# A change to a kernel

A Trainium2 kernel in Tile. Each change is traced through the code before it is run; then its result is given, and at the end why.

## The inputs

From the reference program:

~~~python
D_MODEL = 2048
BATCH = 1
SEQ = 256
DEPTH = 1
D_CONV = D_MODEL // 2
CONV_WIDTH = 3
N_HEADS = 16
N_KV_HEADS = 4
HEAD_DIM = 64
D_ATTN = N_HEADS * HEAD_DIM
D_KV = N_KV_HEADS * HEAD_DIM
WINDOW = 128
BLOCK = 128
ROPE_THETA = 10000.0
N_BRANCH = 2
D_FF = 5632
EPS = 1e-6
SPLIT_SIZES = (D_CONV, D_CONV, D_CONV, D_ATTN, D_KV, D_KV, D_MODEL, D_MODEL)
SPLIT_POINTS = tuple(int(p) for p in np.cumsum(SPLIT_SIZES)[:-1])
D_IN_PROJ = int(sum(SPLIT_SIZES))
kernel_name = "hybrid_gated_shortconv_swa_convffn"
_drawn_inputs = setup_inputs
def setup_inputs(seed: int = 0) -> dict:
    key = jax.random.key(seed)
    ks = jax.random.split(key, 16)
    f32 = jnp.float32
    def nrm(k, shape, fan_in):
        return jax.random.normal(k, shape, f32) * (fan_in ** -0.5)
    x = jax.random.normal(ks[0], (BATCH, SEQ, D_MODEL), f32)
    return {
        "x": x,
        "norm_mix_g": 1.0 + 0.02 * jax.random.normal(ks[1], (DEPTH, D_MODEL), f32),
        "w_in": nrm(ks[2], (DEPTH, D_MODEL, D_IN_PROJ), D_MODEL),
        "b_gate": 0.02 * jax.random.normal(ks[3], (DEPTH, N_BRANCH * D_MODEL), f32),
        "conv_a_w": nrm(ks[4], (DEPTH, CONV_WIDTH, D_CONV), CONV_WIDTH),
        "w_out_a": nrm(ks[5], (DEPTH, D_CONV, D_MODEL), D_CONV),
        "sink_logits": 0.5 * jax.random.normal(ks[6], (DEPTH, N_HEADS), f32),
        "w_o_attn": nrm(ks[7], (DEPTH, D_ATTN, D_MODEL), D_ATTN),
        "w_mix_out": nrm(ks[8], (DEPTH, D_MODEL, D_MODEL), D_MODEL),
        "norm_ffn_g": 1.0 + 0.02 * jax.random.normal(ks[9], (DEPTH, D_MODEL), f32),
        "ffn_w_up": nrm(ks[10], (DEPTH, D_MODEL, 2 * D_FF), D_MODEL),
        "ffn_conv_w": nrm(ks[11], (DEPTH, CONV_WIDTH, 2 * D_FF), CONV_WIDTH),
        "ffn_conv_b": 0.02 * jax.random.normal(ks[12], (DEPTH, 2 * D_FF), f32),
        "ffn_w_down": nrm(ks[13], (DEPTH, D_FF, D_MODEL), D_FF),
        "norm_final_g": 1.0 + 0.02 * jax.random.normal(ks[14], (D_MODEL,), f32),
    }
def setup_inputs(seed=0):
    import zlib
    import numpy as np
    out = dict(_drawn_inputs(seed))
    spreads = {}
    factors = {'norm_mix_g': 2.88,
     'b_gate': 8.0,
     'sink_logits': 64.0,
     'norm_ffn_g': 12.908,
     'ffn_conv_b': 13.439,
     'norm_final_g': 7.759}
    for name, (base, spread) in spreads.items():
        noise = np.random.default_rng([zlib.crc32(name.encode()), seed]).standard_normal(out[name].shape)
        drawn = base * np.exp(spread * noise) if base else spread * noise
        out[name] = __import__('jax').numpy.asarray(drawn.astype(out[name].dtype))
    for name, factor in factors.items():
        out[name] = (out[name] * factor).astype(out[name].dtype)
    return out
~~~

## The kernel

This version passes the check below.

~~~python
from contextlib import ExitStack
import concourse.bass as bass
import concourse.tile as tile
from concourse import mybir
from concourse._compat import with_exitstack
F32 = mybir.dt.float32
F32R = mybir.dt.float32r
AF = mybir.ActivationFunctionType
ALU = mybir.AluOpType
AX = mybir.AxisListType
PSUM = bass.MemoryType.PSUM
P = 128
D = 2048
T = 256
KT = D // P
D_CONV = 1024
HEADS = 16
HD = 64
D_FF = 5632
FT = D_FF // P
EPS = 1e-6
WINDOW = 128
THETA = 10000.0
CH = 8
WIDE = 6
V_GFFN = 0
V_GFIN = V_GFFN + KT
V_BGATE = V_GFIN + KT
V_CONVA = V_BGATE + 2 * KT
V_FCW = V_CONVA + 3 * 8
V_FCB = V_FCW + 3 * 2 * FT
V_SINK = V_FCB + 2 * FT
V_END = V_SINK + HEADS
C_COS = 0
C_SIN = C_COS + T
C_MASK = C_SIN + T
C_ID = C_MASK + T
C_END = C_ID + P
PAIRS = [(t, 4 + t) for t in range(4)] + [(8 + t, 12 + t) for t in range(4)]
@with_exitstack
def hybrid_block_kernel(ctx: ExitStack, tc: tile.TileContext, xT, w_wide, w_in, w_oa, w_o, w_mix, w_up, w_dn, vec, cst, out):
    nc = tc.nc
    ctx.enter_context(tc.manual_schedule())
    cpool = ctx.enter_context(tc.tile_pool(name="cpool", bufs=1))
    wpool = ctx.enter_context(tc.tile_pool(name="wpool", bufs=4))
    spool = ctx.enter_context(tc.tile_pool(name="spool", bufs=2))
    lin = ctx.enter_context(tc.tile_pool(name="lin", bufs=4, space=PSUM))
    aps = ctx.enter_context(tc.tile_pool(name="aps", bufs=1, space=PSUM))
    xg = cpool.tile([P, KT + KT * T], F32, tag="x", name="x")
    x = xg[:, KT:].rearrange("p (k t) -> p k t", t=T)
    vt = cpool.tile([P, V_END], F32, tag="vt", name="vt")
    ct = cpool.tile([P, C_END], F32, tag="ct", name="ct")
    ones = cpool.tile([P, P], F32, tag="ones", name="ones")
    eps = cpool.tile([P, 1], F32, tag="eps", name="eps")
    nsink = cpool.tile([P, HEADS], F32, tag="nsink", name="nsink")
    ident = ct[:, C_ID : C_ID + P]
    def col(i):
        return vt[:, i : i + 1]
    def by_half(a):
        return a.rearrange("p (s h t) -> p h s t", s=2, h=2)
    box = {}
    def lazy(key, make):
        if key not in box:
            box[key] = make()
        return box[key]
    due, active = [], []
    now, count = [0], [0]
    def at(n, fn):
        due.append((n, count[0], fn))
        count[0] += 1
    def later(n, fn):
        at(now[0] + n, fn)
    def begin(fn, *args):
        g = fn(*args)
        if hasattr(g, "send") and next(g, 0) != 0:
            active.append(g)
    def step():
        for g in list(active):
            if next(g, 0) == 0:
                active.remove(g)
    def finish():
        while active:
            step()
    def run_due():
        step()
        while True:
            ready = sorted(d for d in due if d[0] <= now[0])
            if not ready:
                return
            due.remove(ready[0])
            begin(ready[0][2])
    FETCH, HI, LO = 6, 3, 2
    bank_tags = {}
    def run(groups):
        chunks = []
        for size, jobs, wide in groups:
            n = jobs[0][1]
            if wide:
                w, pre = wide
                for k in range(n):
                    stage = lambda s, k=k, pre=pre: pre(s, k)
                    chunks.append((w[k], [(job, k) for job in jobs], stage))
                continue
            for k0 in range(0, n, size):
                k1 = min(n, k0 + size)
                for job in jobs:
                    chunks.append((job[0][:, k0:k1, :], [(job, k) for k in range(k0, k1)], None))
        raws, his, los, banks = {}, {}, {}, {}
        def pieces(c):
            n = len(chunks[c][1])
            return ((0, 2), (2, n)) if c == 0 else ((0, n),)
        def fetch(c):
            w, blocks, pre = chunks[c]
            if pre is not None:
                pre(0)
            raws[c] = wpool.tile([P, CH, P], F32, tag="raw", name="raw", bufs=5)
            nc.sync.dma_start(raws[c][:, : len(blocks), :], w)
        def high(c):
            _, blocks, pre = chunks[c]
            if pre is not None:
                pre(1)
            (_, _, _, _, *halves), k0 = blocks[0]
            if halves:
                last = lazy("last", lambda: cpool.tile([P, FT, P], F32R, tag="B", name="last"))
                his[c] = last[:, k0 : k0 + len(blocks), :]
            else:
                his[c] = wpool.tile([P, CH, P], F32R, tag="whi", name="whi")
            for a, b in pieces(c):
                nc.scalar.copy(his[c][:, a:b, :], raws[c][:, a:b, :])
        def low(c):
            _, blocks, pre = chunks[c]
            if pre is not None:
                pre(2)
            los[c] = wpool.tile([P, CH, P], F32R, tag="wlo", name="wlo", bufs=3)
            raw = raws.pop(c)
            for a, b in pieces(c):
                nc.vector.tensor_tensor(los[c][:, a:b, :], raw[:, a:b, :], his[c][:, a:b, :], op=ALU.subtract)
        nxt = 0
        for c, (_, blocks, _) in enumerate(chunks):
            while nxt <= c + FETCH:
                for fn, i in ((fetch, nxt), (high, nxt - FETCH + HI), (low, nxt - FETCH + LO)):
                    if 0 <= i < len(chunks):
                        fn(i)
                nxt += 1
            hi, lo = his.pop(c), los.pop(c)
            ended = []
            for i, (job, k) in enumerate(blocks):
                _, n, rhs, epi, *halves = job
                if k == 0:
                    tag = bank_tags.get(id(job))
                    pool = aps if tag else lin
                    banks[id(job)] = pool.tile([P, 2 * T], F32, tag=tag or "ps", name="ps")
                ps = banks[id(job)]
                a, last = rhs(k), k == n - 1
                if not last and not (halves and k):
                    nc.tensor.matmul(ps, hi[:, i, :], a, start=k == 0, stop=False)
                nc.tensor.matmul(ps[:, 0:T], lo[:, i, :], a[:, 0:T], start=False, stop=False)
                if halves and k:
                    nc.tensor.matmul(by_half(ps)[:, 0], hi[:, i, :], by_half(a)[:, 0], start=False, stop=last)
                elif last:
                    nc.tensor.matmul(ps, hi[:, i, :], a, start=False, stop=True)
                if last:
                    ended.append(job)
            now[0] += 1
            run_due()
            for job in ended:
                begin(job[3], banks.pop(id(job)))
        finish()
    def split(dst, src):
        nc.scalar.copy(dst[:, 0:T], src)
        yield 1
        nc.vector.tensor_tensor(dst[:, T : 2 * T], src, dst[:, 0:T], op=ALU.subtract)
    def gsplit_hi(dst, src, g):
        nc.scalar.mul(dst[:, 0:T], src, g)
    def gsplit_lo(dst, src, g):
        nc.vector.scalar_tensor_tensor(dst[:, T : 2 * T], src, g, dst[:, 0:T], op0=ALU.mult, op1=ALU.subtract)
    def total(ps, dst=None):
        b = spool.tile([P, T], F32, tag="evb", name="evb")
        nc.scalar.copy(b, ps[:, T : 2 * T])
        yield 1
        if dst is None:
            dst = spool.tile([P, T], F32, tag="evt", name="evt")
        nc.vector.tensor_tensor(dst, ps[:, 0:T], b, op=ALU.add)
        return dst
    rr = {}
    def inv_rms(parts, r, tag="tp"):
        n = r.shape[-1]
        acc = aps.tile([P, 2 * T], F32, tag=tag, name="nps")[:, 0:n]
        for i, a in enumerate(parts):
            nc.tensor.matmul(acc, ones, a, start=i == 0, stop=i == len(parts) - 1)
        yield 1
        r0 = spool.tile([P, T], F32, tag="sq", name="r0")[:, 0:n]
        nc.scalar.activation(r0, acc, AF.Ln, bias=eps)
        v = spool.tile([P, T], F32, tag="evt", name="nv")[:, 0:n]
        nc.vector.tensor_scalar(v, acc, EPS, None, op0=ALU.add)
        nc.scalar.activation(r0, r0, AF.Exp, scale=-0.5)
        yield 1
        t = spool.tile([P, T], F32, tag="evs", name="nt")[:, 0:n]
        nc.vector.tensor_tensor(t, r0, r0, op=ALU.mult)
        nc.vector.scalar_tensor_tensor(t, t, -0.5, v, op0=ALU.mult, op1=ALU.mult)
        nc.vector.scalar_tensor_tensor(r, t, 1.5, r0, op0=ALU.add, op1=ALU.mult)
    def new_r(name):
        rr["r"] = cpool.tile([P, T], F32, tag="r", name=name)
        return rr["r"]
    def conv3(dst, src, w0, w1, w2, bias):
        if bias is None:
            nc.scalar.mul(dst, src, w1)
        else:
            nc.scalar.activation(dst, src, AF.Identity, bias=bias, scale=w1)
        yield 1
        nc.vector.scalar_tensor_tensor(dst[:, 1:T], src[:, 0 : T - 1], w0, dst[:, 1:T], op0=ALU.mult, op1=ALU.add)
        nc.vector.scalar_tensor_tensor(
            dst[:, 0 : T - 1], src[:, 1:T], w2, dst[:, 0 : T - 1], op0=ALU.mult, op1=ALU.add
        )
    def sumsq(k, src, acc):
        sq = spool.tile([P, T], F32, tag="sq", name="sq") if k else acc
        nc.gpsimd.tensor_tensor(sq, src, src, op=ALU.mult)
        if k:
            nc.gpsimd.tensor_tensor(acc, acc, sq, op=ALU.add)
    nc.vector.memset(ones, 1.0 / D)
    nc.vector.memset(eps, EPS)
    nc.scalar.preload_act_table_set("natural_log_exp_and_others")
    xs = cpool.tile([P, KT, 2 * T], F32R, tag="A", name="xs")
    warm = aps.tile([P, 2 * T], F32, tag="tp", name="warm")
    for _ in range(10):
        nc.tensor.matmul(warm[:, 0:P], ones, ones, start=True, stop=True)
    sq1 = cpool.tile([P, KT, T], F32, tag="B", name="sq1")
    x_pieces = {0: (0, 1), 1: (1, 2), 2: (2, 4), 4: (4, 6), 6: (6, 8), 8: (8, 12), 12: (12, 16)}
    def pre_x(stage, k):
        if stage == 0:
            if k in x_pieces:
                a, b = x_pieces[k]
                cols = slice(KT + a * T if a else 0, KT + b * T)
                nc.sync.dma_start(xg[:, cols], xT[:, cols])
            if k == KT - 1:
                nc.sync.dma_start(ct, cst)
                nc.sync.dma_start(vt, vec)
        elif stage == 1:
            gsplit_hi(xs[:, k, :], x[:, k, :], xg[:, k : k + 1])
            q = {5: 0, 9: 4, 13: 8, 15: 12}.get(k)
            if q is not None:
                nc.scalar.square(sq1[:, q : q + 4, :], x[:, q : q + 4, :])
        else:
            gsplit_lo(xs[:, k, :], x[:, k, :], xg[:, k : k + 1])
            q = {11: 4, 14: 8}.get(k)
            if q is not None:
                nc.vector.tensor_tensor(sq1[:, 0:4, :], sq1[:, 0:4, :], sq1[:, q : q + 4, :], op=ALU.add)
    cs = {}
    def r1():
        nc.vector.tensor_tensor(sq1[:, 0:4, :], sq1[:, 0:4, :], sq1[:, 12:16, :], op=ALU.add)
        for n in (2, 1):
            nc.vector.tensor_tensor(sq1[:, 0:n, :], sq1[:, 0:n, :], sq1[:, n : 2 * n, :], op=ALU.add)
        yield 1
        yield 1
        yield from inv_rms([sq1[:, 0, :]], new_r("r1"))
        for name, c in (("cos", C_COS), ("sin", C_SIN)):
            cs[name] = ct[:, c : c + T]
            nc.vector.tensor_tensor(cs[name], cs[name], rr["r"], op=ALU.mult)
        nc.vector.tensor_scalar(nsink, vt[:, V_SINK : V_SINK + HEADS], -1.0, None, op0=ALU.mult)
    p0 = ctx.enter_context(ExitStack())
    def scaled(ps, dst=None):
        t = yield from total(ps)
        if dst is None:
            dst = spool.tile([P, T], F32, tag="evs", name="evs")
        nc.vector.tensor_tensor(dst, t, rr["r"], op=ALU.mult)
        return dst
    p1 = p0.enter_context(tc.tile_pool(name="p1", bufs=1))
    qs = p1.tile([P, 4, 2, 2, T], F32R, tag="qs", name="qs")
    kh = p1.tile([P, 2, 2, T], F32R, tag="kh", name="kh")
    kl = p1.tile([P, 2, 2, T], F32R, tag="kl", name="kl")
    vtok = p1.tile([P, 2, T], F32, tag="vtok", name="vtok")
    def rope(raw):
        yield 1
        rot = p1.tile([P, 2, T], F32, tag="rot", name="rot")
        rcos = p1.tile([P, 2, T], F32, tag="rcos", name="rcos")
        for s, d in ((32, 0), (0, 32), (96, 64), (64, 96)):
            nc.sync.dma_start(rot[d : d + 32], raw[s : s + 32])
        for i in range(2):
            nc.vector.tensor_tensor(rcos[:, i, :], raw[:, i, :], cs["cos"], op=ALU.mult)
        yield 1
        yield 1
        two = p1.tile([P, 2, 2, T], F32, tag="two", name="two")
        for i in range(2):
            nc.vector.tensor_tensor(rot[:, i, :], rot[:, i, :], cs["sin"], op=ALU.mult)
        for e in range(2):
            h = slice(64 * e, 64 * e + 64)
            nc.vector.tensor_tensor(two[h, e], rcos[h], rot[h], op=ALU.add)
        yield 1
        for e in range(2):
            nc.sync.dma_start(two[64 - 64 * e : 128 - 64 * e, e], two[64 * e : 64 * e + 64, e])
        yield 1
        yield 1
        return two
    def rope_k(raw):
        two = yield from rope(raw)
        nc.scalar.copy(kh, two)
        yield 1
        nc.vector.tensor_tensor(kl, two, kh, op=ALU.subtract)
    def rope_q(raw, t):
        two = yield from rope(raw)
        q = qs[:, t // 2]
        nc.scalar.copy(q, two)
        yield 1
        for e in range(2):
            h = slice(64 - 64 * e, 128 - 64 * e)
            nc.vector.tensor_tensor(q[h, e], two[h, e], q[h, e], op=ALU.subtract)
    def epi_qk(i, ps):
        if i % 2 == 0:
            box["qk"] = p1.tile([P, 2, T], F32, tag="qkraw", name="qkraw", bufs=2)
        raw = box["qk"]
        yield from total(ps, raw[:, i % 2, :])
        if i == 1:
            yield from rope_k(raw)
        elif i % 2 == 1:
            yield from rope_q(raw, i - 3)
    def epi_v(i, ps):
        v = p1.tile([P, T], F32, tag="vraw", name="vraw", bufs=2)
        yield from scaled(ps, v)
        yield 1
        yield 1
        tp = aps.tile([P, 2, T], F32, tag="tp", name="vtp")
        for b in range(2):
            nc.tensor.transpose(tp[:, b, 0:P], v[:, b * P : (b + 1) * P], ident)
        yield 1
        nc.scalar.copy(vtok[:, :, i * P : (i + 1) * P], tp[:, :, 0:P])
    probs = {}
    mask = ct[:, C_MASK : C_MASK + T]
    def att_scores(t, e):
        kv = t // 4
        sc = aps.tile([P, 2, T], F32, tag=f"s{e}", name=f"s{e}")
        for n in range(2):
            q = qs[:, t // 2, e, t % 2, n * P : (n + 1) * P]
            nc.tensor.matmul(sc[:, n, :], q, kh[:, e, kv, :], start=True, stop=False)
            nc.tensor.matmul(sc[:, n, :], q, kl[:, e, kv, :], start=False, stop=True)
        h = PAIRS[t][e]
        sink, ns = col(V_SINK + h), nsink[:, h : h + 1]
        flat = sc.rearrange("p n t -> p (n t)")
        nc.vector.tensor_tensor(flat[:, P : 3 * P], flat[:, P : 3 * P], mask, op=ALU.add)
        st = p1.tile([P, 8], F32, tag="st", name="st", bufs=4)
        mx, nm, den, es = (st[:, 2 * i : 2 * i + 2] for i in range(4))
        nc.vector.tensor_reduce(mx, sc, axis=AX.X, op=ALU.max, negate=True)
        nc.vector.tensor_scalar(nm, mx, HD**-0.5, ns, op0=ALU.mult, op1=ALU.min)
        yield 1
        p = p1.tile([P, 2, T], F32, tag="p", name="p", bufs=3)
        for n in range(2):
            nc.scalar.activation(
                p[:, n, :], sc[:, n, :], AF.Exp, bias=nm[:, n : n + 1], scale=HD**-0.5, accum_out=den[:, n : n + 1]
            )
        nc.scalar.activation(es, nm, AF.Exp, bias=sink)
        yield 1
        nc.vector.tensor_tensor(den, den, es, op=ALU.add)
        nc.vector.reciprocal(den, den)
        for n in range(2):
            nc.vector.tensor_scalar(p[:, n, :], p[:, n, :], den[:, n : n + 1], None, op0=ALU.mult)
        probs[t, e] = p
    def att_turn(t, e):
        p = probs.pop((t, e))
        tp = aps.tile([P, 2, T], F32, tag="tp", name="ptp")
        for b in range(2):
            for n in range(2):
                nc.tensor.transpose(tp[:, b, n * P : (n + 1) * P], p[:, n, b * P : (b + 1) * P], ident)
        yield 1
        pT = p1.tile([P, 2, T], F32, tag="pT", name="pT", bufs=2)
        nc.scalar.copy(pT, tp)
        probs[t, e] = pT
    def att_out(t):
        kv = t // 4
        o = aps.tile([P, 2 * T], F32, tag="av", name="av")
        pT = [probs.pop((t, e)) for e in range(2)]
        for b in range(2):
            for e in range(2):
                v0 = 128 * kv + 64 * e
                nc.tensor.matmul(
                    o[64 * e : 64 * e + 64, 0:T], vtok[:, b, v0 : v0 + HD], pT[e][:, b, :], start=b == 0, stop=b == 1
                )
        yield 1
        yield from split(box["B"][:, 8 + t, :], o[:, 0:T])
    conv = {}
    def epi_conv(j, what, ps):
        z = p1.tile([P, T], F32, tag="cvz", name=f"cv{what}", bufs=4)
        conv[what] = z
        yield from scaled(ps, z)
        if what == "v":
            u = conv["c"]
            nc.vector.tensor_tensor(u, u, z, op=ALU.mult)
            yield 1
            y = p1.tile([P, T], F32, tag="cvz", name="cvy", bufs=4)
            conv["y"] = y
            yield from conv3(y, u, col(V_CONVA + j), col(V_CONVA + 8 + j), col(V_CONVA + 16 + j), None)
        elif what == "b":
            y = conv["y"]
            nc.vector.tensor_tensor(y, y, z, op=ALU.mult)
            yield 1
            yield from split(box["B"][:, j, :], y)
    xr = lambda k: xs[:, k, :]
    def start_b():
        box["B"] = cpool.tile([P, 16, 2 * T], F32R, tag="B", name="ya_att")
    def after(n, epi):
        def go(ps):
            for _ in range(n):
                yield 1
            yield from epi(ps)
        return go
    def qk(i):
        return lambda ps: epi_qk(i, ps)
    def cv(j, what):
        return lambda ps: epi_conv(j, what, ps)
    first = [
        (None, KT, xr, qk(0)),
        (None, KT, xr, qk(1)),
        (None, KT, xr, after(1, lambda ps: epi_v(0, ps))),
        (None, KT, xr, after(1, lambda ps: epi_v(1, ps))),
        (None, KT, xr, after(2, cv(0, "c"))),
        (None, KT, xr, after(3, cv(0, "v"))),
    ]
    assert len(first) == WIDE
    for job, tag in zip(first[3:], ("s0", "s1", "av")):
        bank_tags[id(job)] = tag
    at(14, r1)
    groups = [(None, first, (w_wide, pre_x))]
    def single(w, n, rhs, epi, size=CH):
        return (size, [(w, n, rhs, epi)], None)
    rest = [qk(2 + i) for i in range(8)] + [cv(0, "b")] + [cv(j, what) for j in range(1, 8) for what in "cvb"]
    for i, epi in enumerate(rest):
        groups.append(single(w_in[i], KT, xr, epi))
    at(20, start_b)
    for t in range(8):
        for n, fn in (
            (0, lambda t=t: att_scores(t, 0)),
            (3, lambda t=t: att_scores(t, 1)),
            (5, lambda t=t: att_turn(t, 0)),
            (8, lambda t=t: att_turn(t, 1)),
            (10, lambda t=t: att_out(t)),
        ):
            at(29 + 21 * t // 4 + n, fn)
    def start_gates():
        p0.close()
        p1b = p0.enter_context(tc.tile_pool(name="p1b", bufs=1))
        return p1b.tile([P, 2 * KT, T], F32, tag="gates", name="gates")
    def epi_gate(i, ps):
        z = yield from scaled(ps)
        yield 1
        gates = lazy("gates", start_gates)
        nc.scalar.activation(gates[:, i, :], z, AF.Sigmoid, bias=col(V_BGATE + i))
    def epi_ya(m, ps):
        t = yield from total(ps)
        gates = box["gates"]
        nc.vector.tensor_tensor(gates[:, m, :], gates[:, m, :], t, op=ALU.mult)
    merged = lambda: lazy("m", lambda: cpool.tile([P, KT, 2 * T], F32R, tag="A", name="ms"))
    hsplit = lambda: lazy("h", lambda: cpool.tile([P, KT, 2 * T], F32R, tag="B", name="hs"))
    def epi_yb(m, ps):
        gates = box["gates"]
        t = yield from total(ps)
        nc.vector.tensor_tensor(t, t, gates[:, KT + m, :], op=ALU.mult)
        nc.vector.tensor_tensor(t, t, gates[:, m, :], op=ALU.add)
        yield 1
        yield from split(merged()[:, m, :], t)
    acc2 = spool.tile([P, T], F32, tag="acc", name="acc2", bufs=1)
    def epi_mix(m, ps):
        yield 1
        for i in range(2):
            nc.vector.tensor_tensor(x[:, m, :], x[:, m, :], ps[:, i * T : i * T + T], op=ALU.add)
        yield 1
        gsplit_hi(hsplit()[:, m, :], x[:, m, :], col(V_GFFN + m))
        sumsq(m, x[:, m, :], acc2)
        if m == KT - 1:
            later(3, r2)
        yield 1
        gsplit_lo(hsplit()[:, m, :], x[:, m, :], col(V_GFFN + m))
    for i in range(2 * KT):
        groups.append(single(w_in[len(rest) + i], KT, xr, lambda ps, i=i: epi_gate(i, ps)))
    for m in range(KT):
        groups.append(single(w_oa[m], 8, lambda k: box["B"][:, k, :], lambda ps, m=m: epi_ya(m, ps)))
        groups.append(single(w_o[m], 8, lambda k: box["B"][:, 8 + k, :], lambda ps, m=m: epi_yb(m, ps)))
    def outer_first(jobs, n):
        groups.append((4, jobs[:n], None))
        groups.extend((CH, [job], None) for job in jobs[n:])
    outer_first([(w_mix[m], KT, lambda k: merged()[:, k, :], lambda ps, m=m: epi_mix(m, ps)) for m in range(KT)], 3)
    def start_ffn():
        p0.close()
        box["p2"] = p0.enter_context(tc.tile_pool(name="p2", bufs=1))
        actA = cpool.tile([P, KT, 2 * T], F32R, tag="A", name="actA")
        actC = box["p2"].tile([P, FT - KT, 2 * T], F32R, tag="actC", name="actC")
        return actA, actC
    def act(k):
        actA, actC = box["act"]
        return actA[:, k, :] if k < KT else actC[:, k - KT, :]
    half = {}
    def r2():
        yield from inv_rms([acc2], new_r("r2"))
    def epi_up(i, which, ps):
        c = i + which * FT
        t = yield from scaled(ps)
        yield 1
        lazy("act", start_ffn)
        p2 = box["p2"]
        y = p2.tile([P, T], F32, tag=f"up{which}", name=f"up{which}", bufs=2)
        yield from conv3(y, t, col(V_FCW + c), col(V_FCW + 2 * FT + c), col(V_FCW + 4 * FT + c), col(V_FCB + c))
        if which == 0:
            yield 1
            s = p2.tile([P, T], F32, tag="sg", name="sg", bufs=2)
            half[i] = s
            nc.scalar.activation(s, y, AF.Sigmoid)
            yield 1
            nc.vector.tensor_tensor(s, s, y, op=ALU.mult)
        else:
            s = half.pop(i)
            nc.vector.tensor_tensor(s, s, y, op=ALU.mult)
            yield 1
            yield from split(act(i), s)
    def epi_dn(m, ps):
        yield 1
        if m == 0:
            box["acc3"] = spool.tile([P, T], F32, tag="acc", name="acc3", bufs=1)
            nc.scalar.preload_act_table_set("natural_log_exp_and_others")
        h = x[:, m, :]
        for i in range(2):
            nc.vector.tensor_tensor(h, h, ps[:, i * T : i * T + T], op=ALU.add)
        sumsq(m, h, box["acc3"])
        nc.scalar.mul(h, h, col(V_GFIN + m))
    def finale(ps):
        m, H = KT - 1, T // 2
        r, acc, hi = new_r("r3"), box["acc3"], box["last"]
        more = lin.tile([P, 2 * T], F32, tag="ps", name="more")[:, 0:T]
        def second(a, b):
            for k in range(a, b):
                nc.tensor.matmul(more, hi[:, k, :], by_half(act(k))[:, 1], start=k == 1, stop=k == FT - 1)
        def add(h, part):
            nc.vector.tensor_tensor(h, h, part, op=ALU.add)
        for half in range(2):
            cols = slice(half * H, half * H + H)
            h = x[:, m, cols]
            if half == 0:
                add(h, by_half(ps)[:, 0, 0])
                add(h, by_half(ps)[:, 0, 1])
                second(1, 16)
            else:
                add(h, more[:, 0:H])
                add(h, more[:, H : 2 * H])
            sq = spool.tile([P, T], F32, tag="sq", name="sq")[:, 0:H]
            nc.scalar.square(sq, h)
            for i, _ in enumerate(inv_rms([acc[:, cols], sq], r[:, cols], tag=("tp", "av")[half])):
                if half == 0 and i == 0:
                    second(16, FT)
                    add(x[:, m, H:T], by_half(ps)[:, 1, 0])
                    add(x[:, m, H:T], by_half(ps)[:, 1, 1])
            nc.scalar.mul(h, h, col(V_GFIN + m))
            for i, (a, b) in enumerate(((0, 1), (1, 4), (4, 8), (8, 12), (12, 16))):
                eng = nc.gpsimd if half == 0 and a == 8 else nc.vector
                y = x[:, a:b, cols]
                eng.tensor_tensor(y, y, r[:, cols].unsqueeze(1).to_broadcast([P, b - a, H]), op=ALU.mult)
                (nc.scalar if half and i % 2 else nc.sync).dma_start(out[half, :, a:b, :], y)
    jobs = []
    for i in range(FT):
        for which in range(2):
            epi = lambda ps, i=i, which=which: epi_up(i, which, ps)
            jobs.append((w_up[2 * i + which], KT, lambda k: hsplit()[:, k, :], epi))
    outer_first(jobs, 3)
    jobs = [(w_dn[m], FT, act, lambda ps, m=m: epi_dn(m, ps)) for m in range(KT - 1)]
    outer_first(jobs + [(w_dn[KT - 1], FT, act, finale, True)], 2)
    run(groups)
    assert not due, due
def _constants():
    import numpy as np
    half = HD // 2
    inv = np.float32(THETA) ** (-np.arange(half, dtype=np.float32) / np.float32(half))
    ang = (np.arange(T, dtype=np.float32)[:, None] * inv[None, :]).astype(np.float32).astype(np.float64)
    p = np.arange(P)
    c = np.zeros((P, C_END), np.float32)
    c[:, C_COS : C_COS + T] = np.cos(ang).T[p % half]
    sign = np.where(p % HD < half, -1.0, 1.0)[:, None]
    c[:, C_SIN : C_SIN + T] = sign * np.sin(ang).T[p % half]
    q, k = p[:, None], np.arange(P)[None, :]
    c[:, C_MASK : C_MASK + P] = np.where(k + P - q <= WINDOW, 0.0, -1e30)
    c[:, C_MASK + P : C_MASK + T] = np.where(q + P - k <= WINDOW, 0.0, -1e30)
    c[:, C_ID : C_ID + P] = np.eye(P)
    return c
def _layout(a):
    import numpy as np
    def tiles(w):
        k, n = w.shape
        return np.ascontiguousarray(w.reshape(k // P, P, n // P, P).transpose(2, 1, 0, 3))
    def cols(v):
        return v.reshape(-1, P).T
    w = a["w_in"][0]
    cv, dc = 3 * D_CONV, D_CONV
    q0, k0, v0, g0 = cv, cv + 1024, cv + 1280, cv + 1536
    heads = [h for pair in PAIRS for h in pair]
    wide = list(range(k0, k0 + 256)) + list(range(v0, v0 + 256))
    wide += list(range(dc, dc + P)) + list(range(2 * dc, 2 * dc + P))
    order = []
    for h in heads:
        order += range(q0 + HD * h, q0 + HD * (h + 1))
    order += range(0, P)
    for j in range(1, 8):
        for base in (dc, 2 * dc, 0):
            order += range(base + P * j, base + P * (j + 1))
    order += range(g0, g0 + 2 * D)
    up = []
    for i in range(FT):
        up += list(range(P * i, P * (i + 1))) + list(range(D_FF + P * i, D_FF + P * (i + 1)))
    att = [HD * h + d for h in heads for d in range(HD)]
    f32 = np.float32
    x = a["x"][0].T.reshape(KT, P, T).transpose(1, 0, 2)
    vec = np.concatenate(
        [
            cols(a["norm_ffn_g"][0]),
            cols(a["norm_final_g"]),
            cols(a["b_gate"][0]),
            cols(a["conv_a_w"][0]),
            cols(a["ffn_conv_w"][0]),
            cols(a["ffn_conv_b"][0]),
            np.broadcast_to(a["sink_logits"][0], (P, HEADS)),
        ],
        axis=1,
    )
    return {
        "xT": np.concatenate([cols(a["norm_mix_g"][0]), x.reshape(P, KT * T)], axis=1),
        "w_wide": np.ascontiguousarray(w[:, wide].reshape(KT, P, WIDE, P)),
        "w_in": tiles(w[:, order]),
        "w_oa": tiles(a["w_out_a"][0]),
        "w_o": tiles(a["w_o_attn"][0][att, :]),
        "w_mix": tiles(a["w_mix_out"][0]),
        "w_up": tiles(a["ffn_w_up"][0][:, up]),
        "w_dn": tiles(a["ffn_w_down"][0]),
        "vec": np.ascontiguousarray(vec),
        "cst": _constants(),
    }
def kernel(**inputs):
    import numpy as _np
    import concourse.bacc as _bacc
    import concourse.tile as _tile
    from concourse.bass_utils import run_bass_kernel_spmd as _run
    nc = _bacc.Bacc("TRN2", target_bir_lowering=False, num_devices=1)
    arrays, args = {}, []
    for name, a in _layout({k: _np.asarray(v) for k, v in inputs.items()}).items():
        arrays[f"in_{name}_dram"] = a
        args.append(nc.dram_tensor(f"in_{name}_dram", a.shape, F32, kind="ExternalInput").ap())
    args.append(nc.dram_tensor("out_0_dram", (2, P, KT, T // 2), F32, kind="ExternalOutput").ap())
    with _tile.TileContext(nc) as tc:
        hybrid_block_kernel(tc, *args)
    r = _run(nc, [arrays], core_ids=[0])
    o = r.results[0]["out_0_dram"]
    return _np.ascontiguousarray(o.transpose(0, 3, 2, 1)).reshape(1, T, D)
~~~

## The check

Each version is built for the chip and then run in the instruction-level simulator with its race detector on. The run must end, and the outputs must be finite and agree with the reference within bounds. A version can fail by a data race, a semaphore race, a deadlock, NaN or inf, wrong values, a read of memory that it has not written, or a refusal by the build. The simulator fills memory that was never written with NaN and refuses most reads of bytes that still belong to an earlier tile. Tile gives a tile its slot at its first write; tiles of one tag take their slots in the order in which the code first writes them, while other ready work may be reordered; a deadlock over slots is found when the kernel is built.

## Change 1, to the kernel above

~~~diff
--- before.py
+++ after.py
@@ -114,7 +114,9 @@
             if pre is not None:
                 pre(0)
             raws[c] = wpool.tile([P, CH, P], F32, tag="raw", name="raw", bufs=5)
-            nc.sync.dma_start(raws[c][:, : len(blocks), :], w)
+            for i, (a, b) in enumerate(pieces(c)):
+                queue = nc.scalar if c == 0 and i == 0 else nc.sync
+                queue.dma_start(raws[c][:, a:b, :], w[:, a:b, :])
         def high(c):
             _, blocks, pre = chunks[c]
             if pre is not None:
@@ -219,15 +221,17 @@
             nc.gpsimd.tensor_tensor(acc, acc, sq, op=ALU.add)
     nc.vector.memset(ones, 1.0 / D)
     nc.vector.memset(eps, EPS)
-    nc.scalar.preload_act_table_set("natural_log_exp_and_others")
     xs = cpool.tile([P, KT, 2 * T], F32R, tag="A", name="xs")
     warm = aps.tile([P, 2 * T], F32, tag="tp", name="warm")
     for _ in range(10):
         nc.tensor.matmul(warm[:, 0:P], ones, ones, start=True, stop=True)
     sq1 = cpool.tile([P, KT, T], F32, tag="B", name="sq1")
-    x_pieces = {0: (0, 1), 1: (1, 2), 2: (2, 4), 4: (4, 6), 6: (6, 8), 8: (8, 12), 12: (12, 16)}
+    x_pieces = {k: (k, k + 1) for k in range(4)}
+    x_pieces.update({4: (4, 6), 6: (6, 8), 8: (8, 12), 12: (12, 16)})
     def pre_x(stage, k):
         if stage == 0:
+            if k == 1:
+                nc.scalar.preload_act_table_set("natural_log_exp_and_others")
             if k in x_pieces:
                 a, b = x_pieces[k]
                 cols = slice(KT + a * T if a else 0, KT + b * T)
@@ -316,8 +320,8 @@
     def epi_v(i, ps):
         v = p1.tile([P, T], F32, tag="vraw", name="vraw", bufs=2)
         yield from scaled(ps, v)
-        yield 1
-        yield 1
+        for _ in range(3 + 3 * i):
+            yield 1
         tp = aps.tile([P, 2, T], F32, tag="tp", name="vtp")
         for b in range(2):
             nc.tensor.transpose(tp[:, b, 0:P], v[:, b * P : (b + 1) * P], ident)
@@ -520,36 +524,74 @@
         nc.scalar.mul(h, h, col(V_GFIN + m))
     def finale(ps):
         m, H = KT - 1, T // 2
-        r, acc, hi = new_r("r3"), box["acc3"], box["last"]
+        acc, hi = box["acc3"], box["last"]
         more = lin.tile([P, 2 * T], F32, tag="ps", name="more")[:, 0:T]
         def second(a, b):
             for k in range(a, b):
                 nc.tensor.matmul(more, hi[:, k, :], by_half(act(k))[:, 1], start=k == 1, stop=k == FT - 1)
-        def add(h, part):
+        def cols(half):
+            return slice(half * H, half * H + H)
+        def add(half, part):
+            h = x[:, m, cols(half)]
             nc.vector.tensor_tensor(h, h, part, op=ALU.add)
-        for half in range(2):
-            cols = slice(half * H, half * H + H)
-            h = x[:, m, cols]
-            if half == 0:
-                add(h, by_half(ps)[:, 0, 0])
-                add(h, by_half(ps)[:, 0, 1])
-                second(1, 16)
-            else:
-                add(h, more[:, 0:H])
-                add(h, more[:, H : 2 * H])
+        sums = [aps.tile([P, 2 * T], F32, tag=tag, name="nps")[:, 0:H] for tag in ("tp", "av")]
+        rs = [aps.tile([P, 2 * T], F32, tag=tag, name="r3")[:, 0:H] for tag in ("s0", "s1")]
+        r = new_r("r3")
+        ys = {}
+        def sum_before(half):
+            nc.tensor.matmul(sums[half], ones, acc[:, cols(half)], start=True, stop=False)
+        def norm(half):
+            h = x[:, m, cols(half)]
             sq = spool.tile([P, T], F32, tag="sq", name="sq")[:, 0:H]
             nc.scalar.square(sq, h)
-            for i, _ in enumerate(inv_rms([acc[:, cols], sq], r[:, cols], tag=("tp", "av")[half])):
-                if half == 0 and i == 0:
-                    second(16, FT)
-                    add(x[:, m, H:T], by_half(ps)[:, 1, 0])
-                    add(x[:, m, H:T], by_half(ps)[:, 1, 1])
+            nc.tensor.matmul(sums[half], ones, sq, start=False, stop=True)
+            ln = spool.tile([P, T], F32, tag="evb", name="ln")[:, 0:H]
+            nc.scalar.activation(ln, sums[half], AF.Ln, bias=eps)
+            v = spool.tile([P, T], F32, tag="evt", name="nv")[:, 0:H]
+            nc.vector.tensor_scalar(v, sums[half], EPS, None, op0=ALU.add)
+            r0 = spool.tile([P, T], F32, tag="sq", name="r0")[:, 0:H]
+            nc.scalar.activation(r0, ln, AF.Exp, scale=-0.5)
             nc.scalar.mul(h, h, col(V_GFIN + m))
-            for i, (a, b) in enumerate(((0, 1), (1, 4), (4, 8), (8, 12), (12, 16))):
-                eng = nc.gpsimd if half == 0 and a == 8 else nc.vector
-                y = x[:, a:b, cols]
-                eng.tensor_tensor(y, y, r[:, cols].unsqueeze(1).to_broadcast([P, b - a, H]), op=ALU.mult)
-                (nc.scalar if half and i % 2 else nc.sync).dma_start(out[half, :, a:b, :], y)
+            t = spool.tile([P, T], F32, tag="evs", name="nt")[:, 0:H]
+            nc.vector.tensor_tensor(t, r0, r0, op=ALU.mult)
+            nc.vector.scalar_tensor_tensor(t, t, -0.5, v, op0=ALU.mult, op1=ALU.mult)
+            for dst in (rs[half], r[:, cols(half)]):
+                nc.vector.scalar_tensor_tensor(dst, t, 1.5, r0, op0=ALU.add, op1=ALU.mult)
+                yield 1
+        def scale(half, a, b, eng, queue):
+            if (half, a // CH) not in ys:
+                ys[half, a // CH] = wpool.tile([P, CH, P], F32, tag="raw", name="y", bufs=5)
+            y = ys[half, a // CH][:, a % CH : a % CH + b - a, :]
+            by = rs[half] if eng is nc.vector else r[:, cols(half)]
+            eng.tensor_tensor(y, x[:, a:b, cols(half)], by.unsqueeze(1).to_broadcast([P, b - a, H]), op=ALU.mult)
+            queue.dma_start(out[half, :, a:b, :], y)
+        add(0, by_half(ps)[:, 0, 0])
+        add(0, by_half(ps)[:, 0, 1])
+        second(1, 16)
+        sum_before(0)
+        for _ in norm(0):
+            pass
+        sum_before(1)
+        second(16, FT)
+        for i in range(2):
+            add(1, by_half(ps)[:, 1, i])
+        scale(0, 8, 12, nc.gpsimd, nc.sync)
+        for a, b in ((0, 4), (4, 8)):
+            scale(0, a, b, nc.vector, nc.sync)
+        for i in range(2):
+            add(1, more[:, i * H : i * H + H])
+        scale(0, 12, 16, nc.vector, nc.sync)
+        n = norm(1)
+        next(n)
+        scale(1, 0, 2, nc.vector, nc.sync)
+        next(n)
+        for a, b, eng, queue in (
+            (2, 5, nc.vector, nc.scalar),
+            (12, 16, nc.gpsimd, nc.sync),
+            (5, 8, nc.vector, nc.scalar),
+            (8, 12, nc.vector, nc.sync),
+        ):
+            scale(1, a, b, eng, queue)
     jobs = []
     for i in range(FT):
         for which in range(2):
~~~

### Trace

1. Hunks in order.
- `fetch`: the chunk DMA becomes one DMA per piece. Chunk 0's first piece goes on the scalar queue. Tag `raw`.
- Table preload moves from the preamble into `pre_x` stage 0, k == 1.
- `x_pieces`: (2,4) becomes (2,3) and (3,4).
- `epi_v`: two yields become `3 + 3 * i`. Tags `vraw`, `tp`, and tile `vtok`.
- `finale`: rewritten. PSUM tags `tp`, `av` (sums) and `s0`, `s1` (`rs`). SBUF tags `r`, `sq`, `evb`, `evt`, `evs`. Outputs staged in four `raw` tiles named `y`.

2. `fetch`. For c = 0 the wide chunk has 6 blocks, so `pieces(0)` is (0,2),(2,6); `w_wide[0]` is [128,6,128], and both slices stay inside it. For c = 1 the only piece is (0,6); a later 8-block chunk gives (0,8), and an `outer_first` chunk of 4 gives (0,4). Is any block left unloaded? The pieces tile 0..n exactly, and `high` and `low` read the same pieces. The two DMAs of chunk 0 write disjoint columns on different queues. Each reader `nc.scalar.copy(his[c][:, a:b, :], raws[c][:, a:b, :])` depends on the DMA of its own piece through Tile's access history. Covered.

3. Preload. The run loop at c = 0 does nxt = 0: `fetch(0)`; nxt = 1: `fetch(1)`, which calls `pre(0)` with k = 1; nxt = 3: `high(0)`, whose `gsplit_hi` is the first ACTIVATE. Does any ACTIVATE come before the load? The scalar queue holds only the chunk 0 DMA before it; the preamble uses vector memsets and PE matmuls. The load still comes first.

4. `x_pieces`. k = 0 gives columns 0..272 (gains plus x tile 0); k = 2 gives 528..784; k = 3 gives 784..1040; k = 4 gives 1040..1552; the last, 12, ends at 16 + 4096. `gsplit_hi` for k = 3 is issued at nxt = 6, after `fetch(3)` at nxt = 3. All sixteen tiles are written before they are read.

5. `epi_v`. Wide jobs end at now = 16. Through `after(1, …)` the evacuation copy falls at 17 and the write of `v` at 18, behind r1, which is earlier in `active` and writes `r` at 18. For i = 0, yields at 18, 19, 20 put the transposes at 21 and the `vtok` copy at 22. For i = 1, six yields put transposes at 24 and the copy at 25. Could another `tp` tile cut in? r1's accumulator is written at 16 and last read at 17; the first `att_turn` begins at 29 + 5 = 34. Could `vtok` be late? `att_out(0)` is at 39. `vraw` has 2 buffers for two tiles. The single `tp` slot now has its reader issued before its next writer.

6. `finale` call mode. It contains no yield itself (only the nested `norm` does), so it returns None, and `begin` does not add it to `active`. `norm(0)` is drained by the for loop; `norm(1)` gets two `next` calls. First `next`: matmul, Ln, Exp, gain multiply, Newton steps, write of `rs[1]`. Second: write of `r[:, 128:256]`. Nothing after the second yield matters.

7. PSUM space and sharing. `lin` has 4 banks and `aps` has tags `tp`, `s0`, `s1`, `av`: 8 in total, no new tag. Earlier tenants of `s0`, `s1`, `av` were the wide jobs and the attention, whose readers were issued long before. Does an accumulation group lose its bits? `sums[1]` is opened by `sum_before(1)` with start=True, then `second(16, FT)` writes `more` in a `lin` bank, then `ones, sq` closes it. The Trainium skill on PSUM confines a first matmul's clearing to its own 2 KiB bank, and these are separate banks. ScalarE's Ln and VectorE's `tensor_scalar` both read `sums`; the same skill warns that such reads collide, but Tile orders same-bank pairs of two engines.

8. Operands. `rs[half]` is a VectorE fp32 write into PSUM, which is legal. `scale` on vector has one SBUF input, `x`, and one PSUM input, `rs`. Does GpSimd touch PSUM? `by = rs[half] if eng is nc.vector else r[:, cols(half)]` gives it `r`, in SBUF. For half 0, `r` is written because `norm(0)` is drained before `scale(0, 8, 12, nc.gpsimd, …)`. For half 1, GpSimd's 12..16 follows the second `next`, and vector's 0..2 follows the first, which wrote `rs[1]`.

9. Values. x tile 15, half 0: both `ps` parts added, squared, then multiplied by the final gain, and read by `scale(0, 12, 16)` later. Half 1: `add(1, by_half(ps)[:, 1, i])` for i = 0, 1, then `more[:, 0:128]` and `more[:, 128:256]`, before `norm(1)`. `more` gathers k = 1..15 and 16..43, with start at 1 and stop at 43. `acc` holds m = 0..14; the squares of tile 15 come before its gain multiply. Newton's formula equals `inv_rms`: t = -0.5·r0²·v, then (t + 1.5)·r0.

10. Coverage of `out`. Half 0: 8–12, 0–4, 4–8, 12–16. Half 1: 0–2, 2–5, 12–16, 5–8, 8–12. All 16 tiles appear in each half once. The keys (half, a // 8) give four `y` tiles. (2,5) lands in 2:5, (5,8) in 5:8, (12,16) in 4:8, none past 8. Different writers use disjoint slices, and each DMA reads the slice just written.

11. Slot cycles? Four `y` tiles in 5 `raw` slots never wait on each other, only on weight chunks whose `high` and `low` are already issued. `sq` takes sq, r0, sq, r0 over 2 slots: the third waits for the half 0 PE matmul, the fourth for the last `r0` read, which writes `r`; all come earlier in their queues. `evb`, `evt`, `evs` take one tile per half in 2 slots. `r3` waits for r2's readers in `scaled`, which ended with the up projection. `acc`'s last GpSimd add, from m = 14, was issued several chunks before `finale`. No circular wait appears.

12. Weighing. Shapes, ordering and slots all close. The riskiest new access is GpSimd's scaled product beside a PSUM-held factor, closed by the `by = …` line and by the second `next(n)` before GpSimd's half 1 call. The version is forecast to pass.

Verdict before the run: it passes the check (chance of passing: 90 in 100).

### Result

The version passed the check.

## Why change 1 passed

A near version deadlocked:

~~~text
DeadlockException: Deadlock detected!
Tile vtp_624 (needed by I-625, InstMatmult from kernel.py::324) is waiting for a slot of tag 'tp' of pool 'aps' (bufs=1); all of that tag's slots are held by vtp_621.
Tile wlo_668 (needed by I-669, InstTensorTensor from kernel.py::137) is waiting for a slot of tag 'wlo' (without tag= or offset=, a tile's tag is its name) of pool 'wpool' (bufs=3); all of that tag's slots are held by wlo_568, wlo_598, wlo_638.
[cut]
~~~

From that version to this one (the hunks that bear on the fault; 8 others are left out):

~~~diff
--- before.py
+++ after.py
@@ -318,14 +321,11 @@
         v = p1.tile([P, T], F32, tag="vraw", name="vraw", bufs=2)
         yield from scaled(ps, v)
-        yield 1
-        yield 1
+        for _ in range(3 + 3 * i):
+            yield 1
         tp = aps.tile([P, 2, T], F32, tag="tp", name="vtp")
         for b in range(2):
             nc.tensor.transpose(tp[:, b, 0:P], v[:, b * P : (b + 1) * P], ident)
         yield 1
-        c = slice(i * P, (i + 1) * P)
-        nc.scalar.copy(vhi[:, :, c], tp[:, :, 0:P])
-        yield 1
-        nc.vector.tensor_tensor(vlo[:, :, c], tp[:, :, 0:P], vhi[:, :, c], op=ALU.subtract)
+        nc.scalar.copy(vtok[:, :, i * P : (i + 1) * P], tp[:, :, 0:P])
     probs = {}
     mask = ct[:, C_MASK : C_MASK + T]
~~~

The fragile place is the single `tp` bank in `epi_v`. In the near version both `v` epilogues transpose in the same trip: PE's I-625 needs vtp_621's slot, whose last reader is the vector subtract into `vlo`, issued two trips later. In that second trip `low` comes first. `wlo` has three slots, so I-669 waits for a tile whose matmuls stand behind I-625 on PE. The subtract stands behind I-669 on VectorE. The named holders, wlo_568, wlo_598 and wlo_638, fit the three chunks after the transposes (likely). The rule is slot counts from the code plus VectorE and PE each issuing in the order written, which `tc.manual_schedule()` fixes in this kernel.

This version has `for _ in range(3 + 3 * i)`: transposes at 21 and 24, and the only reader, `nc.scalar.copy(vtok...)`, at 22 and 25. The first tile is read before the second is written. The kernel before change 1 also transposed both in one trip; its protection was that sole scalar copy one trip later, behind a `high` whose `whi` slot belonged to a chunk already multiplied. Either difference alone probably suffices.

The trace in hindsight. Step 5 decided it: it counted 21, 22, 24 and 25 and found the `tp` reader issued before the next writer. It did not follow the cycle through `wlo` and the VectorE queue, which the near message shows. Step 11 looked for slot cycles only in `finale`. The pass settles the doubts of steps 7 and 11: those about slots, the `y` tiles' included, at the build, and that about the bank sharing for the simulator; for the chip it does not settle the bank sharing. No step rested on left-out lines; the collision answer in step 7 rests on Tile's same-bank ordering.

To carry over. When two epilogues share a one-slot PSUM tag, count the trips from the first tile's write to its last reader, and check whether that reader's queue first meets a weight-slot wait on matmuls standing behind the second tile's write.
